# A change to a kernel

A Trainium2 kernel in raw Bass. Each change is traced through the code before it is run; then its result is given, and at the end why.

## The inputs

From the reference program:

~~~python
D_MODEL = 1024
BATCH = 1
SEQ = 512
DEPTH = 2
DEC_BATCH = 8
DEC_SEQ = 16
PAST_LEN = 512
CHUNK = 64
N_META = 16
N_MIXERS = 2
N_GLA = (DEPTH + 1) // 2
N_CONV = DEPTH // 2
GLA_HEADS = 4
GLA_DK = D_MODEL // 2 // GLA_HEADS
GLA_DV = D_MODEL // GLA_HEADS
GLA_HK = GLA_HEADS * GLA_DK
GLA_HV = GLA_HEADS * GLA_DV
GLA_GATE_RANK = 16
GLA_TAU = 16.0
GLA_IN = 2 * GLA_HK + 2 * GLA_HV + GLA_GATE_RANK
CONV_W = 3
D_FF = 2816
EPS = 1e-6
kernel_name = "hybrid_gla_shortconv_convffn_stream_step"
_drawn_inputs = setup_inputs
def setup_inputs(seed: int = 0) -> dict:
    key = jax.random.key(seed)
    ks = jax.random.split(key, 24)
    def nrm(k, shape, scale):
        return jax.random.normal(k, shape, jnp.float32) * scale
    D, F2 = D_MODEL, 2 * D_FF
    return {
        "x_prompt": nrm(ks[0], (BATCH, SEQ, D), 1.0),
        "x_sample": nrm(ks[1], (DEC_BATCH, DEC_SEQ, D), 1.0),
        "state_gla": nrm(ks[2], (N_GLA, DEC_BATCH, GLA_HEADS, GLA_DK, GLA_DV), 1.0),
        "cache_conv": nrm(ks[3], (N_CONV, DEC_BATCH, CONV_W - 1, D), 1.0),
        "cache_ffn": nrm(ks[4], (DEPTH, DEC_BATCH, CONV_W - 1, F2), 1.0),
        "meta": nrm(ks[5], (N_META, D), 1.0),
        "norm_mix": 1.0 + nrm(ks[6], (DEPTH, D), 0.05),
        "norm_ffn": 1.0 + nrm(ks[7], (DEPTH, D), 0.05),
        "norm_final": 1.0 + nrm(ks[8], (D,), 0.05),
        "gla_w_in": nrm(ks[9], (N_GLA, D, GLA_IN), D ** -0.5),
        "gla_w_gate_up": nrm(ks[10], (N_GLA, GLA_GATE_RANK, GLA_HK), GLA_GATE_RANK ** -0.5),
        "gla_b_gate": nrm(ks[11], (N_GLA, GLA_HK), 0.1),
        "gla_head_gain": 1.0 + nrm(ks[12], (N_GLA, GLA_HEADS, GLA_DV), 0.05),
        "gla_w_out": nrm(ks[13], (N_GLA, GLA_HV, D), GLA_HV ** -0.5),
        "sc_w_in": nrm(ks[14], (N_CONV, D, 3 * D), D ** -0.5),
        "sc_conv_w": nrm(ks[15], (N_CONV, CONV_W, D), CONV_W ** -0.5),
        "sc_w_out": nrm(ks[16], (N_CONV, D, D), D ** -0.5),
        "ffn_w_up": nrm(ks[17], (DEPTH, D, F2), D ** -0.5),
        "ffn_conv_w": nrm(ks[18], (DEPTH, CONV_W, F2), CONV_W ** -0.5),
        "ffn_conv_b": nrm(ks[19], (DEPTH, F2), 0.01),
        "ffn_w_down": nrm(ks[20], (DEPTH, D_FF, D), D_FF ** -0.5),
    }
def setup_inputs(seed=0):
    import zlib
    import numpy as np
    out = dict(_drawn_inputs(seed))
    spreads = {}
    factors = {'ffn_conv_b': 5.579}
    for name, (base, spread) in spreads.items():
        noise = np.random.default_rng([zlib.crc32(name.encode()), seed]).standard_normal(out[name].shape)
        drawn = base * np.exp(spread * noise) if base else spread * noise
        out[name] = __import__('jax').numpy.asarray(drawn.astype(out[name].dtype))
    for name, factor in factors.items():
        out[name] = (out[name] * factor).astype(out[name].dtype)
    return out
~~~

## The kernel

This version passes the check below. Parts that the changes do not touch are left out, as marked.

~~~python
import concourse.bass as bass
from concourse import mybir
F32 = mybir.dt.float32
F32R = mybir.dt.float32r
U8 = mybir.dt.uint8
I32 = mybir.dt.int32
ALU = mybir.AluOpType
ACT = mybir.ActivationFunctionType
AX = mybir.AxisListType
P = 128
D = 1024
KT = D // P
PROMPT = 16 + 512
SEQS, SLEN = 8, 16
SAMPLE = SEQS * SLEN
TOK = PROMPT + SAMPLE
HALF = TOK // 2
HP = PROMPT // 2
HEADS, DV = 4, 256
CH = 128
NCH = PROMPT // CH
TAIL = NCH * CH
FF = 2816
FT = FF // P
ZT = 2 * FT
PADDED = 2 + PROMPT + SEQS * (2 + SLEN)
SB = 2 + PROMPT
SW = 2 + SLEN
YN = PADDED - 2
LAST = PROMPT
ZW = LAST + (1 + SEQS) * SW
BANK = 512
RING = 4
TAU = 16.0
LEVELS = [1, 2, 4, 8, 16, 32, 64]
N_UNITS = 2 * HEADS + 16 + 8 + 2 * (ZT + FT) + 24 + 8
GROUPS = FT // 2
TRIPS = (GROUPS - 3) // 2
RING_TURNS = 3
POOL_OUT = 3
MIX_G = 4
C_NORM, C_BGATE, C_GAIN = 0, 40, 44
C_SCW, C_FFN = 52, 76
C_CCACHE = C_FFN + 2 * ZT * 4
C_EVEN = C_CCACHE + KT * 16
C_ODD, C_EPS, C_HALF_EPS = C_EVEN + 1, C_EVEN + 2, C_EVEN + 3
N_PAR = C_EVEN + 4
EPS = 1e-6
ROOT_ORDER = [("norm", 0)] + [("head_norm", h) for h in range(HEADS)] + [("norm", n) for n in range(1, 5)]
class SlotPlan:
    def __init__(self):
        self.used = [0] * RING
        self.next = 0
        self.steps = {}
    def straight(self, *names):
        for name in names:
            p = self.next % RING
            self.steps[name] = (p, self.used[p], 0)
            self.used[p] += 1
            self.next += 1
    def loop(self, names, trips):
        per = [0] * RING
        where = [(self.next + j) % RING for j in range(len(names))]
        for p in where:
            per[p] += 1
        seen = [0] * RING
        for name, p in zip(names, where):
            self.steps[name] = (p, self.used[p] + seen[p], per[p])
            seen[p] += 1
        for p in range(RING):
            self.used[p] += trips * per[p]
        self.next += len(names)
    def at(self, name, i=0):
        p, base, per = self.steps[name]
        return p, (base + per * i if per else base)
def plan_slots():
# ... lines 77 to 95 left out
    for layer in range(2):
# ... lines 97 to 109 left out
        for g in range(2):
            body += [("down", layer, g, m) for m in range(KT)] + [("z", layer, 2 + g, j) for j in range(4)]
        s.loop(body, TRIPS)
        s.straight(*[("down", layer, 8, m) for m in range(KT)])
        s.straight(*[("z", layer, 10, j) for j in range(4)])
        s.straight(*[("down", layer, 9, m) for m in range(KT)])
        s.straight(*[("down", layer, 10, m) for m in range(KT)])
    s.straight(("norm", 4))
    return s
def build(nc, x_in, w_in, wgd_in, wgu_in, par_in, reset_in, mask_in, s0_in, zc_in,
          y_out, sp_out, ss_out, zl_out, cl_out):
    slots = plan_slots()
    base = (nc.sbuf_base + 31) // 32 * 32
    at = [base]
    def sb(name, shape, dt=F32, offset=None, size=None):
        if offset is not None:
            return nc.alloc_sbuf_tensor_at(name, shape, dt, offset=offset)
        n = 4
        for d in shape[1:]:
            n *= d
        t = nc.alloc_sbuf_tensor_at(name, shape, dt, offset=at[0])
        at[0] += (n + 31) // 32 * 32
        return t
# ... lines 133 to 139 left out
    wh = sb("wh", [P, RING, 8, P], F32R)
    wl = sb("wl", [P, RING, 8, P], F32R)
    par = sb("par", [P, N_PAR])
    rstd = sb("rstd", [P, TOK])
    ones = sb("ones", [P, P])
# ... lines 145 to 155 left out
    AT = sb("AT", [P, HEADS, TOK])
    spare = at[0]
    osq = sb("osq", [P, 2, TOK])
# ... lines 159 to 176 left out
    osum = sb("osum", [P, TOK], offset=xh_at + 32768 + 2 * T4)
    kd = sb("kd", [P, 7, P], offset=b_at)
    chain = sb("chain", [P, 5, DV], offset=b_at + 3584)
    head_std = AT[:, 0, :]
# ... lines 181 to 183 left out
    gh = sb("gh", [P, 4, TOK], F32R)
    gl = sb("gl", [P, 4, TOK], F32R)
# ... lines 186 to 190 left out
    cg = sb("cg", [P, TOK])
# ... lines 192 to 194 left out
    sq = sb("sq", [P, KT, TOK])
# ... lines 196 to 201 left out
    ps = nc.alloc_psum_tensor("ps", [P, RING, 2 * BANK], F32)
# ... lines 203 to 207 left out
    sem = {n: nc.alloc_semaphore(n) for n in names}
    filled = [nc.alloc_semaphore(f"filled{i}") for i in range(RING)]
    freed = [nc.alloc_semaphore(f"freed{i}") for i in range(RING)]
    landed = [nc.alloc_semaphore(f"landed{i}") for i in range(RING)]
    x_in_s = [nc.alloc_semaphore(f"x_in{i}") for i in range(KT)]
    snew_stored = [nc.alloc_semaphore(f"snew_stored{i}") for i in range(2)]
    s0_in_s = [nc.alloc_semaphore(f"s0_in{i}") for i in range(2)]
    def two(ap):
        return ap.rearrange("p (h t) -> p h t", h=2)
    def slot(p, n=HALF):
        return ps[:, p, :].rearrange("p (h t) -> p h t", h=2)[:, :, 0:n]
    def blocks(ap, n):
        return ap.rearrange("p (n t) -> p n t", t=n)
    def later(ap, m):
        return blocks(ap, 2 * m)[:, :, m:2 * m]
    def norm_col(n, m):
        return par[:, C_NORM + 8 * n + m:C_NORM + 8 * n + m + 1]
    block = nc.Block()
    block.__enter__()
    @block.sync
    def _(sp):
        sp.dma_start(raw[:, 0, :, :], w_in[0]).then_inc(landed[0], 16)
        sp.dma_start(par[:, :], par_in).then_inc(sem["par_in"], 16)
        for k in range(KT):
            sp.dma_start(x[:, k, :], x_in[:, k, :]).then_inc(x_in_s[k], 16)
            if k == KT // 2 - 1:
                sp.dma_start(raw[:, 1, :, :], w_in[1]).then_inc(landed[1], 16)
        for j in (2, 3):
            sp.dma_start(raw[:, j, :, :], w_in[j]).then_inc(landed[j], 16)
        with sp.Fori(0, N_UNITS // RING - 1) as i:
            for j in range(RING):
                sp.wait_ge(sem["lo_done"], RING * i + j + 1)
                sp.dma_start(raw[:, j, :, :], w_in[bass.ds(RING * i + (RING + j), 1)]
                             .rearrange("u p m n -> p (u m) n")).then_inc(landed[j], 16)
    @block.gpsimd
    def _(pool):
        pool.memset(ones[:, :], 1.0)
        pool.memset(ident[:, :], 0.0)
        pool.drain()
        pool.affine_select(out=ident[:, :], in_=ident[:, :], compare_op=ALU.not_equal, fill=1.0, base=0,
                           pattern=[[-1, P]], channel_multiplier=1).then_inc(sem["consts"], 1)
        def low(j, done):
            pool.wait_ge(sem["hi_done"], done)
            pool.tensor_tensor(wl[:, j, :, :], raw[:, j, :, :], wh[:, j, :, :].bitcast(F32),
                               ALU.subtract).then_inc(sem["lo_done"], 1)
        pool.wait_ge(sem["lo_done"], 1)
        for j in range(1, RING):
            low(j, j + 1)
        before_out = 2 * HEADS // RING + 4
        with pool.Fori(0, before_out) as i:
            for j in range(RING):
                low(j, RING * i + (RING + j + 1))
        for k in range(KT):
            pool.wait_ge(sem["oh_done"], k + 1)
            pool.tensor_tensor(ol[:, k, :], qk[:, k, :], oh[:, k, :].bitcast(F32),
                               ALU.subtract).then_inc(sem["o_done"], 1)
        with pool.Fori(0, N_UNITS // RING - 1 - before_out) as i:
            for j in range(RING):
                low(j, RING * i + (RING * (1 + before_out) + j + 1))
        pool.wait_ge(sem["gained"], POOL_OUT)
        pool.wait_ge(sem["final_std"], 1)
        for m in range(KT - POOL_OUT, KT):
            pool.tensor_tensor(x[:, m, :], x[:, m, :], rstd[:, :], ALU.mult).then_inc(sem["pool_out"], 1)
    @block.tensor
    def _(pe):
        unit = [0]
        def open_slot(step, i=0):
            p, n = slots.at(step, i)
            if not (isinstance(n, int) and n == 0):
                pe.wait_ge(freed[p], n)
            return p
        def copied(step):
            p, n = slots.at(step)
            pe.wait_ge(freed[p], n + 1)
        def weights(n_ready):
            pe.wait_ge(sem["lo_done"], n_ready)
        def project(step, hi, lo, n_ready, ring, cut, i=0, release=1, before=None):
            p = open_slot(step, i)
            weights(n_ready)
            halves = ((0, 0, cut), (BANK, cut, TOK))
            for k in range(KT):
                if before:
                    before(k)
                for w, v in ((wh, hi), (wh, lo), (wl, hi)):
                    for c, a, z in halves:
# ... lines 293 to 295 left out
                        if k == 0 and w is wh and v is hi and c and release:
                            mm.then_inc(sem["units_used"], release)
            mm.then_inc(filled[p], 1)
        def project_down(step, f0, n_ready, rings, i=0, release=1, g_count=None):
            weights(n_ready)
            pe.wait_ge(sem["g_done"], g_count)
            for m in range(KT):
                p = open_slot(step(m), i)
                for f in range(2):
                    for w, v in ((wh, gh), (wh, gl), (wl, gh)):
                        for c, a in ((0, 0), (BANK, HALF)):
                            mm = pe.matmul(ps[:, p, c:c + HALF], w[:, rings[f], m, :], v[:, f0 + f, a:a + HALF],
                                           start=(f == 0 and w is wh and v is gh), stop=(f == 1 and w is wl))
                            if m == 0 and f == 0 and w is wh and v is gh and c:
                                mm.then_inc(sem["units_used"], release)
                mm.then_inc(filled[p], 1)
        def norm_sum(n):
            p = open_slot(("norm", n))
            pe.wait_ge(sem["sum_done"], n + 1)
            src = sq0 if n == 0 else sq
            for c, a in ((0, 0), (BANK, HALF)):
                mm = pe.matmul(ps[:, p, c:c + HALF], ones[:, :], src[:, 0, a:a + HALF], start=True, stop=True)
            mm.then_inc(filled[p], 1)
        n_unit = 0
        def x_ready(n):
            return lambda k: pe.wait_ge(sem["xs_lo"], KT * n + k + 1)
        def norm_amid(n):
            return lambda k: norm_sum(n) if k == KT // 2 else None
# ... lines 324 to 355 left out
            def queries(ap, a, z):
                return later(ap[:, a:z], LEVELS[lv - 1]) if lv else ap[:, a:z]
            def product(a, z):
                return pe.matmul(queries(ps[:, p, :], a, z), ks[:, a:a + P], queries(qs, a, z), start=True, stop=True)
# ... lines 360 to 366 left out
        def to_tokens(step, src):
            p = open_slot(step)
            for t, a in enumerate(starts):
                mm = pe.transpose(ps[:, p, t * P:(t + 1) * P], src[:, a:a + P], ident[:, :])
            mm.then_inc(filled[p], 1)
        def value(kind, h, e):
            nonlocal n_unit
            project((kind, h, e), xh, xl, n_unit + 1, n_unit % RING, HALF)
            n_unit += 1
        def transpose_v(h, e):
            copied(("v", h, e))
            to_tokens(("vT", h, e), stage[:, e, :])
        def transpose_k(h):
            pe.wait_ge(sem["lev_done"], 9 * h + 8)
            to_tokens(("kT", h), qk[:, 2 * h, :])
# ... lines 382 to 398 left out
        def update(h, j, n, lhsT, rhs):
            p, _ = slots.at(("U", h, j))
            return pe.matmul(ps[:, p, n * DV:(n + 1) * DV], lhsT, rhs, start=True, stop=True,
                             skip_group_check=True), p
        def head_norm(h):
            p = open_slot(("head_norm", h))
            pe.wait_ge(sem["osum_done"], h + 1)
            for c, a in ((0, 0), (BANK, HALF)):
                mm = pe.matmul(ps[:, p, c:c + HALF], ones[:, :], osum[:, a:a + HALF], start=True, stop=True)
            mm.then_inc(filled[p], 1)
# ... lines 409 to 442 left out
                def mm_o(a, z, lhsT, rhs, start, stop):
                    return pe.matmul(ps[:, p, a:z], lhsT, rhs, start=start, stop=stop, skip_group_check=True)
# ... lines 445 to 456 left out
        EARLY = 3
# ... lines 458 to 469 left out
        for m in range(EARLY):
            p, _ = slots.at(("w_out", m))
            for k in (KT - 2, KT - 1):
                pe.wait_ge(sem["o_done"], k + 1)
                for w, v in ((wh, oh), (wh, ol), (wl, oh)):
                    for c, a in ((0, 0), (BANK, HALF)):
                        mm = pe.matmul(ps[:, p, c:c + HALF], w[:, (n_unit + m) % RING, k, :], v[:, k, a:a + HALF],
                                       start=False, stop=(k == KT - 1 and w is wl))
                        if m and k == KT - 2 and c and w is wh and v is oh:
                            mm.then_inc(sem["units_used"], 1)
            mm.then_inc(filled[p], 1)
        n_unit += EARLY
        for m in range(EARLY, KT):
            project(("w_out", m), oh, ol, n_unit + 1, n_unit % RING, HALF)
            n_unit += 1
        g_before = 0
        for layer in range(2):
            if layer == 1:
# ... lines 488 to 500 left out
                g_before += 2 * MIX_G
            def z_units(g, i=0, release=1, norm=None):
                nonlocal n_unit
                for j in range(4):
                    u = n_unit + j
                    project(("z", layer, g, j), xh, xl, 12 * i + (u + 1), u % RING, HP, i=i,
                            release=release if j == 0 else 1,
                            before=(x_ready(norm), norm_amid(norm))[j] if norm is not None and j < 2 else None)
                n_unit += 4
            def down_units(g, count, i=0, release=1):
                nonlocal n_unit
                u = n_unit
                project_down(lambda m: ("down", layer, g, m), 2 * (g % 2), 12 * i + (u + 2),
                             [u % RING, (u + 1) % RING], i=i, release=release, g_count=count)
                n_unit += 2
# ... lines 516 to 519 left out
                    down_units(g, 4 * i + (g_before + 2 * g + 2), i=i)
                    z_units(2 + g, i=i, release=2)
            n_unit += 12 * (TRIPS - 1)
            down_units(8, g_before + 18)
            z_units(10, release=2)
            down_units(9, g_before + 20)
            down_units(10, g_before + 22, release=2)
            g_before += FT
        norm_sum(4)
        assert n_unit == N_UNITS
    @block.vector
    def _(dve):
        def take(step, i=0):
            p, n = slots.at(step, i)
            dve.wait_ge(filled[p], n + 1)
            return p
        def split_low(n, m):
            dve.wait_ge(sem["xs_hi"], KT * min(n, 3) + m + 1)
            dve.scalar_tensor_tensor(out=xl[:, m, :], in0=x[:, m, :], scalar=norm_col(n, m),
                                     in1=xh[:, m, :].bitcast(F32), op0=ALU.mult,
                                     op1=ALU.subtract).then_inc(sem["xs_lo"], 1)
        def add_square(n, m):
            if m == 0:
                return
            dve.wait_ge(sem["sq_done"], KT * n + m + 1)
            if m > 1:
                dve.drain()
            total, src = (sq0 if n == 0 else sq)[:, 0, :], (sq0 if n == 0 else sq)[:, m, :]
            ins = dve.tensor_tensor(total, total, src, ALU.add)
            if m == KT - 1:
                ins.then_inc(sem["sum_done"], 1)
        def inverse_root(n_root, step, r, v, d):
            p = take(step)
            dve.wait_ge(sem["log_done"], n_root + 1)
            dve.tensor_scalar(two(v), slot(p), -0.5 / d, par[:, C_HALF_EPS:C_HALF_EPS + 1], ALU.mult,
                              ALU.add).then_inc(freed[p], 1)
            dve.wait_ge(sem["root_done"], n_root + 1)
            dve.drain()
            dve.tensor_tensor(v, v, r, ALU.mult)
            dve.drain()
            dve.tensor_tensor(v, v, r, ALU.mult)
            dve.drain()
            dve.scalar_tensor_tensor(out=r, in0=v, scalar=1.5, in1=r, op0=ALU.add, op1=ALU.mult)
            dve.drain()
        def invert_std(n):
            inverse_root(ROOT_ORDER.index(("norm", n)), ("norm", n), rstd[:, :], osq[:, 1, :] if n == 0 else cg[:, :], D)
        def update_x(steps, n):
            for m in range(KT):
                p = take(steps(m))
                dve.tensor_tensor(two(x[:, m, :]), slot(p), two(x[:, m, :]), ALU.add).then_inc(freed[p], 1)
                if m:
                    if n < 4:
                        split_low(n, m - 1)
                    if n in (1, 4):
                        add_square(n, m - 1)
            if n < 4:
                split_low(n, KT - 1)
            for m in [KT - 1] if n in (1, 4) else range(KT):
                add_square(n, m)
        dve.wait_ge(sem["hi_done"], 1)
        dve.tensor_tensor(wl[:, 0, :, :], raw[:, 0, :, :], wh[:, 0, :, :].bitcast(F32),
                          ALU.subtract).then_inc(sem["lo_done"], 1)
        dve.wait_ge(sem["par_in"], 16)
        for m in range(KT):
# ... lines 584 to 594 left out
        def take_kq(h):
            p = take(("k", h))
            dve.tensor_tensor(two(qk[:, 2 * h, :]), slot(p), two(rstd[:, :]), ALU.mult).then_inc(freed[p], 1)
            p = take(("q", h))
            dve.scalar_tensor_tensor(out=two(qk[:, 2 * h + 1, :]), in0=slot(p), scalar=float(P) ** -0.5,
                                     in1=two(rstd[:, :]), op0=ALU.mult, op1=ALU.mult).then_inc(freed[p], 1)
        take_kq(0)
        p = take("gate_down")
        dve.tensor_tensor(two(gd[:, :]), slot(p)[0:32], two(rstd[0:32, :]), ALU.mult).then_inc(freed[p], 1)
        for h in range(HEADS):
            p = take(("gate_up", h))
            dve.tensor_scalar(two(pre[:, h, :]), slot(p), par[:, C_BGATE + h:C_BGATE + h + 1], None,
                              ALU.add).then_inc(freed[p], 1)
        take_kq(1)
        dve.wait_ge(sem["soft_done"], 1)
# ... lines 610 to 617 left out
        def width(t):
            return TOK if LEVELS[t] < SLEN else TAIL
        def distance(h, t):
# ... lines 621 to 627 left out
            for a, z, m in ((0, TAIL, CH), (TAIL, TOK, SLEN)):
                bb = blocks(b[:, h, a:z], m)
                ref = bb[:, :, m - 1:m].to_broadcast([P, (z - a) // m, m])
                last = dve.tensor_tensor(blocks(dE[:, t % 2, a:z], m), ref, bb, ALU.subtract)
            last.then_inc(sem["d_done"], 1)
        def decayed(h, t):
            dve.wait_ge(sem["e_done"], 9 * h + t + 1)
            k, q = qk[:, 2 * h, :], qk[:, 2 * h + 1, :]
            if t < 7:
                m, w = LEVELS[t], width(t)
                for src, part in ((k, slice(0, m)), (q, slice(m, 2 * m))):
                    last = dve.tensor_tensor(blocks(lev[:, t % 2, 0:w], 2 * m)[:, :, part],
                                             blocks(dE[:, t % 2, 0:w], 2 * m)[:, :, part],
                                             blocks(src[:, 0:w], 2 * m)[:, :, part], ALU.mult)
            else:
                src = k if t == 7 else q
                last = dve.tensor_tensor(src, src, dE[:, t % 2, :], ALU.mult)
            last.then_inc(sem["lev_done"], 1)
        def keep(h, lv):
            p = take(("A", h, lv))
            if lv == 0:
                out, m, src = AT[:, h, :], mask[:, 0, :], ps[:, p, 0:TOK]
            else:
                out, m, src = (later(a[:, 0:width(lv - 1)], LEVELS[lv - 1])
                               for a in (AT[:, h, :], mask[:, lv, :], ps[:, p, :]))
            dve.copy_predicated(out, m, src).then_inc(freed[p], 1)
        def take_value(kind, h, e):
            if kind == "v" and h:
                dve.wait_ge(sem["r_silu"], 2 * (h - 1) + e + 1)
            if kind == "r":
                take(("vT", h, e))
            p = take((kind, h, e))
            dve.tensor_tensor(two(stage[:, e, :]), slot(p), two(rstd[:, :]), ALU.mult).then_inc(freed[p], 1)
        for h in range(HEADS):
            dve.memset(AT[:, h, :], 0.0)
# ... lines 663 to 675 left out
                keep(h, 2 * n + 1)
                if n < 3:
                    distance(h, 2 * n + 3)
                decayed(h, 2 * n + 2)
            dve.drain()
        def finish(h):
            inverse_root(ROOT_ORDER.index(("head_norm", h)), ("head_norm", h), head_std, osum[:, :], DV)
            for e in range(2):
                dve.tensor_tensor(qk[:, 2 * h + e, :], o32[:, e, :], head_std,
                                  ALU.mult).then_inc(sem["o_scaled"], 1)
        dve.wait_ge(sem["dec_done"], HEADS)
        for h in range(HEADS):
            if h:
# ... lines 689 to 692 left out
            for c in range(1, NCH):
# ... lines 694 to 696 left out
                if c == NCH - 1:
                    ins.then_inc(freed[p], 1)
                dve.drain()
            dve.wait_ge(s0_in_s[h % 2], 16 * (h // 2 + 1))
            if h >= 2:
                dve.wait_ge(snew_stored[h % 2], 16)
            for s in range(SEQS):
# ... lines 704 to 709 left out
                if n == 3:
                    ins.then_inc(freed[p], 1)
            p = take(("U", h, 3))
            dve.scalar_tensor_tensor(out=chain[:, 4, :], in0=chain[:, 3, :], scalar=dec[:, h, 4:5],
                                     in1=ps[:, p, 0:DV], op0=ALU.mult, op1=ALU.add).then_inc(freed[p], 1)
            if h:
                finish(h - 1)
            for e in range(2):
# ... lines 718 to 721 left out
                dve.scalar_tensor_tensor(out=o32[:, e, :], in0=ps[:, p, 0:TOK],
                                         scalar=par[:, C_GAIN + 2 * h + e:C_GAIN + 2 * h + e + 1],
                                         in1=sr[:, 2 * h + e, :], op0=ALU.mult,
                                         op1=ALU.mult).then_inc(freed[p], 1)
            dve.tensor_tensor(osum[:, :], osq[:, 0, :], osq[:, 1, :], ALU.add).then_inc(sem["osum_done"], 1)
        finish(HEADS - 1)
        dve.drain()
# ... lines 729 to 731 left out
        def convolve(src, out, w_col, bias):
            dve.tensor_scalar(out, src[:, 0:YN], w_col(0), w_col(3) if bias else None, ALU.mult,
                              ALU.add if bias else ALU.bypass)
            for j in (1, 2):
                dve.drain()
                last = dve.scalar_tensor_tensor(out=out, in0=src[:, j:j + YN], scalar=w_col(j), in1=out,
                                                op0=ALU.mult, op1=ALU.add)
            return last
        def gate_hidden(gate, f):
            up = y[:, 1, :]
            dve.tensor_tensor(hh[:, 0:PROMPT], gate[0][:, 0:PROMPT], up[:, 0:PROMPT], ALU.mult)
            dve.tensor_tensor(blocks(hh[:, PROMPT:TOK], SLEN), gate[1],
                              blocks(up[:, SB:PADDED], SW)[:, :, 0:SLEN], ALU.mult)
            dve.drain()
            dve.tensor_copy(gh[:, f, :], hh[:, :])
            dve.drain()
            dve.tensor_tensor(gl[:, f, :], hh[:, :], gh[:, f, :].bitcast(F32),
                              ALU.subtract).then_inc(sem["g_done"], 1)
        def take_padded(p, zi, factor, cut):
            if cut == HP:
                dve.tensor_tensor(zp[:, zi, 2:SB].rearrange("p (h t) -> p h t", h=2), slot(p, HP),
                                  factor[:, 0:PROMPT].rearrange("p (h t) -> p h t", h=2), ALU.mult)
            else:
                dve.tensor_tensor(zp[:, zi, 2:2 + cut], ps[:, p, 0:cut], factor[:, 0:cut], ALU.mult)
                dve.tensor_tensor(zp[:, zi, 2 + cut:SB], ps[:, p, BANK:BANK + PROMPT - cut],
                                  factor[:, cut:PROMPT], ALU.mult)
            a = BANK + PROMPT - cut
            dve.tensor_tensor(blocks(zp[:, zi, SB:PADDED], SW)[:, :, 2:SW], blocks(ps[:, p, a:a + SAMPLE], SLEN),
                              blocks(factor[:, PROMPT:TOK], SLEN), ALU.mult).then_inc(freed[p], 1)
        def z_unit(step, layer, z, j, i=0):
            zz = z + layer * ZT
            p = take(step, i)
            if not (isinstance(z, int) and zz < 4):
                dve.wait_ge(sem["zl_saved"], zz - 3)
            take_padded(p, j, rstd, HP)
            dve.drain()
            dve.wait_ge(sem["pads_in"], zz + 1)
            def col(c):
                return par[:, bass.ds(zz * 4 + (C_FFN + c), 1)]
            convolve(zp[:, j, :], y[:, j % 2, 0:YN], col, True).then_inc(sem["y_done"], 1)
        def group(layer, g, z0, i=0, f_count=None, late=True):
            for j in range(4):
                z_unit(("z", layer, g, j), layer, z0 + j, j, i)
                if j == 1 or j == 3 and not late:
                    gate_z(g, j, f_count)
        def gate_z(g, j, f_count):
            dve.drain()
            dve.wait_ge(sem["gate_silu"], f_count + (j + 1) // 2)
            gate_hidden((sg[:, :], blocks(sg[:, SB:PADDED], SW)[:, :, 0:SLEN]), 2 * (g % 2) + j // 2)
        def down(layer, g, i=0, late=None):
            for m in range(KT):
                if m == 2 and late:
                    late()
                p = take(("down", layer, g, m), i)
                dve.tensor_tensor(two(x[:, m, :]), slot(p), two(x[:, m, :]), ALU.add).then_inc(freed[p], 1)
            dve.drain()
        def gate_mix(E):
            dve.drain()
            gate_hidden((bg[:, E % 2, :], blocks(bg[:, E % 2, PROMPT:TOK], SLEN)), E % 4)
        def mixer():
            dve.wait_ge(sem["zl_saved"], ZT)
            for g in range(MIX_G + 1):
                if g < MIX_G:
                    for e in range(2):
                        E = 2 * g + e
                        dve.drain()
                        p = take(("mix", g, 3 * e))
                        dve.tensor_tensor(two(bg[:, e, :]), slot(p), two(rstd[:, :]),
                                          ALU.mult).then_inc(freed[p], 1)
                        p = take(("mix", g, 3 * e + 1))
                        dve.tensor_tensor(two(cg[:, :]), slot(p), two(rstd[:, :]), ALU.mult).then_inc(freed[p], 1)
                        dve.drain()
                        dve.tensor_tensor(cg[:, :], cg[:, :], rstd[:, :], ALU.mult)
# ... lines 805 to 816 left out
                if 1 <= g < MIX_G:
                    for m in range(KT):
                        if m == 2:
                            gate_mix(2 * g + 1)
                        p = take(("mix_out", g - 1, m))
                        dve.tensor_tensor(two(x[:, m, :]), slot(p), two(x[:, m, :]), ALU.add).then_inc(freed[p], 1)
                    dve.drain()
            update_x(lambda m: ("mix_out", MIX_G - 1, m), 3)
        for layer in range(2):
# ... lines 826 to 835 left out
                    count = 4 * i + (f0 + 2 + 2 * g)
                    down(layer, g, i, lambda: gate_z(1 + g, 3, count))
                    group(layer, 2 + g, 8 * i + (8 + 4 * g), i, count + 2)
            down(layer, 8, late=lambda: gate_z(9, 3, f0 + 18))
            group(layer, 10, 40, f_count=f0 + 20)
            down(layer, 9, late=lambda: gate_z(10, 3, f0 + 20))
            update_x(lambda m: ("down", layer, 10, m), n + 1)
            if layer == 0:
                invert_std(2)
        invert_std(4)
        dve.drain().then_inc(sem["final_std"], 1)
        for m in range(KT - POOL_OUT):
            dve.scalar_tensor_tensor(out=x[:, m, :], in0=x[:, m, :], scalar=norm_col(4, m), in1=rstd[:, :],
                                     op0=ALU.mult, op1=ALU.mult).then_inc(sem["out_done"], 1)
    @block.scalar
    def _(act):
        def take(step, i=0):
            p, n = slots.at(step, i)
            act.wait_ge(filled[p], n + 1)
            return p
        def copied(step):
            p, n = slots.at(step)
            act.wait_ge(freed[p], n + 1)
        def split_high(n, m):
            act.activation(xh[:, m, :], x[:, m, :], ACT.Copy, scale=norm_col(n, m)).then_inc(sem["xs_hi"], 1)
        def square(n, m):
            act.activation((sq0 if n == 0 else sq)[:, m, :], x[:, m, :], ACT.Square).then_inc(sem["sq_done"], 1)
        def root(step, r, d):
            act.activation(tiny[:, :], ones[:, 0:1], ACT.Ln)
            p = take(step)
            act.activation(two(r), slot(p), ACT.Ln, scale=1.0 / d,
                           bias=par[:, C_EPS:C_EPS + 1]).then_inc(sem["log_done"], 1)
            act.drain()
            act.activation(r, r, ACT.Exp, scale=-0.5).then_inc(sem["root_done"], 1)
        def norm_root(n):
            root(("norm", n), rstd[:, :], D)
        def head_root(h):
            root(("head_norm", h), head_std, DV)
        def split_out(h):
            for e in range(2):
                act.wait_ge(sem["o_scaled"], 2 * h + e + 1)
                act.activation(oh[:, 2 * h + e, :], qk[:, 2 * h + e, :],
                               ACT.Copy).then_inc(sem["oh_done"], 1)
        def norm_inputs(steps, n, u=None):
            for m in range(KT):
                copied(steps(m))
                if n < 4:
                    split_high(n, m)
                square(n, m)
                if n == 4 and m >= KT - POOL_OUT:
                    act.drain()
                    act.activation(x[:, m, :], x[:, m, :], ACT.Copy, scale=norm_col(4, m)).then_inc(sem["gained"], 1)
                if u is not None:
                    high(u + m)
        def high(u, i=0):
            if isinstance(u, int) and u >= N_UNITS:
                return
            j = u % RING
            act.wait_ge(landed[j], 16 * RING_TURNS * i + 16 * (u // RING + 1))
            if u >= RING:
                act.wait_ge(sem["units_used"], RING * RING_TURNS * i + (u - RING + 1))
            act.activation(wh[:, j, :, :], raw[:, j, :, :], ACT.Copy).then_inc(sem["hi_done"], 1)
        high(0)
        act.wait_ge(sem["consts"], 1)
# ... lines 900 to 924 left out
        act.drain()
        act.activation(soft[:, :, :], soft[:, :, :], ACT.Ln, bias=1.0).then_inc(sem["soft_done"], 1)
        for u in range(6, 2 * HEADS + RING):
            high(u)
# ... lines 929 to 942 left out
        def v_to_tokens(h, e):
            p = take(("vT", h, e))
            c = (2 * h + e) * P
            act.copy(v_tok[:, :, c:c + P], blocks(ps[:, p, 0:6 * P], P)).then_inc(freed[p], 1)
        def k_to_tokens(h):
            p = take(("kT", h))
            act.copy(kd[:, 0:5, :], blocks(ps[:, p, 0:5 * P], P))
            for odd in range(2):
                last = act.activation(kd[:, 5 + odd, :], ps[:, p, 5 * P:6 * P], ACT.Copy,
                                      scale=par[:, C_EVEN + odd:C_EVEN + odd + 1])
            last.then_inc(freed[p], 1)
        def gate_r(h, e):
            copied(("r", h, e))
            act.activation(sr[:, 2 * h + e, :], stage[:, e, :], ACT.Silu).then_inc(sem["r_silu"], 1)
# ... lines 957 to 981 left out
        def load_states(h):
            act.dma_start(s0[:, h % 2, :, :], s0_in[:, h, :, :]).then_inc(s0_in_s[h % 2], 16)
# ... lines 984 to 1017 left out
        def pads(z, j, layer):
            zz = z + layer * ZT
            act.copy(blocks(zp[:, j, SB:PADDED], SW)[:, :, 0:2],
                     zc[:, bass.ds(zz, 1), :].rearrange("p z (s w) -> p (z s) w", w=2)
                     ).then_inc(sem["pads_in"], 1)
        def z_unit(z, j, layer, more=True):
            zz = z + layer * ZT
            act.wait_ge(sem["y_done"], zz + 1)
            act.copy(zl[:, bass.ds(zz, 1), :].rearrange("p z (s w) -> p (z s) w", w=2),
                     blocks(zp[:, j, LAST:ZW], SW)[:, :, 0:2]).then_inc(sem["zl_saved"], 1)
        def gate(f_count):
            act.wait_ge(sem["g_done"], f_count[1])
            act.activation(sg[:, 0:YN], y[:, 0, 0:YN], ACT.Silu).then_inc(sem["gate_silu"], 1)
        act.wait_ge(sem["zc_in"], 16)
        g_before = 0
        for layer in range(2):
            if layer == 1:
# ... lines 1035 to 1046 left out
                for g in range(MIX_G):
                    for e in range(2):
                        E = 2 * g + e
# ... lines 1050 to 1075 left out
            def z_group(z0, f, more, i=0):
                nonlocal unit
                for j in range(4):
                    z_unit(z0 + j, j, layer)
                    if j % 2 == 0:
                        gate((None, f + j // 2))
                    if more:
                        pads(z0 + j + 4, j, layer)
                    high(unit, i)
                    unit += 1
            def down_units(i=0):
                nonlocal unit
                high(unit, i)
                high(unit + 1, i)
                unit += 2
# ... lines 1091 to 1106 left out
            unit += 12 * (TRIPS - 1)
            down_units()
            z_group(ZT - 4, g_before + FT - 2, False)
            down_units()
            act.drain()
            g_before += FT
        norm_inputs(lambda m: ("down", 1, GROUPS - 1, m), 4)
        act.dma_start(zl_out[:, ZT:, :], zl[:, ZT:, :]).then_inc(sem["tables_out"], 16)
        norm_root(4)
        act.wait_ge(sem["tables_out"], 48)
    @block.sync
    def _(sp):
        for m in range(KT):
            if m < KT - POOL_OUT:
                sp.wait_ge(sem["out_done"], m + 1)
            else:
                sp.wait_ge(sem["pool_out"], m - (KT - POOL_OUT) + 1)
            sp.dma_start(y_out[:, m, :], x[:, m, :]).then_inc(sem["written"], 16)
        sp.wait_ge(sem["written"], 16 * KT)
    block.__exit__(None, None, None)
def _units(w, cols):
    return [w[:, c:c + P].reshape(KT, P, P).transpose(1, 0, 2) for c in cols]
def _down_units(w, f):
    return [w[P * t:P * (t + 1), :].reshape(P, KT, P) for t in f]
def _weights(gla_w_in, gla_w_out, sc_w_in, sc_w_out, up, down):
    import numpy as np
    units = []
# ... lines 1134 to 1138 left out
    def ffn(layer):
        def z(g):
            return _units(up[layer], [P * f + FF * half for f in (2 * g, 2 * g + 1) for half in range(2)])
        def d(g):
            return _down_units(down[layer], (2 * g, 2 * g + 1))
        out = z(0) + z(1)
        for g in range(2, GROUPS):
            out += d(g - 2) + z(g)
        return out + d(GROUPS - 2) + d(GROUPS - 1)
    def mix_z(g):
        return _units(sc_w_in, [P * e + D * part for e in (2 * g, 2 * g + 1) for part in range(3)])
# ... lines 1150 to 1155 left out
def _tiles(a):
    return a.T.reshape(-1, P, a.shape[0]).transpose(1, 0, 2)
def _masks():
    import numpy as np
    out = np.zeros((P, 8, TOK), np.uint8)
    for start, n in [(c * CH, CH) for c in range(NCH)] + [(TAIL, 16), (PROMPT, SAMPLE)]:
        s, t = np.arange(n)[:, None], np.arange(n)[None, :]
        out[:n, 0, start:start + n] = s == t
        for lv, m in enumerate(LEVELS):
            if m < SLEN or n == CH and start < TAIL:
                out[:n, lv + 1, start:start + n] = (s // (2 * m) == t // (2 * m)) & (s % (2 * m) < m) & (t % (2 * m) >= m)
    return out.reshape(P, -1).view(np.int32)
def kernel(**inputs):
# ... lines 1169 to 1174 left out
    par = np.zeros((P, N_PAR), np.float32)
# ... lines 1176 to 1203 left out
    for name, v in ins.items():
        arrays[name] = np.ascontiguousarray(v)
        args.append(nc.dram_tensor(name, v.shape, mb.dt.from_np(v.dtype), kind="ExternalInput").ap())
    for name, shape in outs.items():
        args.append(nc.dram_tensor(name, shape, mb.dt.float32, kind="ExternalOutput").ap())
# ... lines 1209 to 1220 left out
~~~

## The check

Each version is built for the chip and then run in the instruction-level simulator with its race detector on. The run must end, and the outputs must be finite and agree with the reference within bounds. A version can fail by a data race, a semaphore race, a deadlock, NaN or inf, wrong values, a read of memory that it has not written, or a refusal by the build. The simulator fills memory that was never written with NaN and refuses most reads of bytes that still belong to an earlier tile. The race detector takes semaphore waits and drains, with what follows from them, as order. Queue order serves between TensorE's matmuls and transposes, except in the row-tile case below; on another engine it does not order a compute instruction's write after an earlier compute instruction's read, whatever the distance. It also counts as data races, when nothing orders them, two engines on one PSUM bank and 32-partition quadrant, reads included; two matmuls from different row tiles of one tiling mode into one bank and quadrant; and two Pool instructions in which different Q7 cores both read or both write the same 16 partitions, the cores being counted from each operand's start partition. A wait on an engine's compute instruction covers its earlier compute instructions. Most reads of SBUF or PSUM bytes last written under another tensor's name are refused, padding included.

## Change 1, to the kernel above

~~~diff
--- before.py
+++ after.py
@@ -46,7 +46,7 @@
 C_ODD, C_EPS, C_HALF_EPS = C_EVEN + 1, C_EVEN + 2, C_EVEN + 3
 N_PAR = C_EVEN + 4
 EPS = 1e-6
-ROOT_ORDER = [("norm", 0)] + [("head_norm", h) for h in range(HEADS)] + [("norm", n) for n in range(1, 5)]
+ROOT_ORDER = [("norm", 0)] + [("head_norm", h) for h in range(HEADS)] + [("norm", n) for n in range(1, 4)] + [("last_norm", c) for c in range(2)]
 class SlotPlan:
     def __init__(self):
         self.used = [0] * RING
@@ -113,8 +113,10 @@
         s.straight(*[("down", layer, 8, m) for m in range(KT)])
         s.straight(*[("z", layer, 10, j) for j in range(4)])
         s.straight(*[("down", layer, 9, m) for m in range(KT)])
-        s.straight(*[("down", layer, 10, m) for m in range(KT)])
-    s.straight(("norm", 4))
+        if layer == 0:
+            s.straight(*[("down", layer, 10, m) for m in range(KT)])
+    s.straight(*[("last", 0, m) for m in range(KT)], *[("last", 1, m) for m in range(KT // 2)], ("last_norm", 0),
+               *[("last", 1, m) for m in range(KT // 2, KT)], ("last_norm", 1))
     return s
 def build(nc, x_in, w_in, wgd_in, wgu_in, par_in, reset_in, mask_in, s0_in, zc_in,
           y_out, sp_out, ss_out, zl_out, cl_out):
@@ -220,6 +222,10 @@
         return ap.rearrange("p (n t) -> p n t", t=n)
     def later(ap, m):
         return blocks(ap, 2 * m)[:, :, m:2 * m]
+    def half(c):
+        return slice(c * HALF, (c + 1) * HALF)
+    def bank(p, c):
+        return ps[:, p, c * BANK:c * BANK + HALF]
     def norm_col(n, m):
         return par[:, C_NORM + 8 * n + m:C_NORM + 8 * n + m + 1]
     block = nc.Block()
@@ -264,10 +270,12 @@
         with pool.Fori(0, N_UNITS // RING - 1 - before_out) as i:
             for j in range(RING):
                 low(j, RING * i + (RING * (1 + before_out) + j + 1))
-        pool.wait_ge(sem["gained"], POOL_OUT)
-        pool.wait_ge(sem["final_std"], 1)
-        for m in range(KT - POOL_OUT, KT):
-            pool.tensor_tensor(x[:, m, :], x[:, m, :], rstd[:, :], ALU.mult).then_inc(sem["pool_out"], 1)
+        for c in range(2):
+            pool.wait_ge(sem["gained"], POOL_OUT * (c + 1))
+            pool.wait_ge(sem["final_std"], c + 1)
+            for m in range(KT - POOL_OUT, KT):
+                pool.tensor_tensor(x[:, m, half(c)], x[:, m, half(c)], rstd[:, half(c)],
+                                   ALU.mult).then_inc(sem["pool_out"], 1)
     @block.tensor
     def _(pe):
         unit = [0]
@@ -523,9 +531,27 @@
             down_units(8, g_before + 18)
             z_units(10, release=2)
             down_units(9, g_before + 20)
-            down_units(10, g_before + 22, release=2)
+            if layer == 0:
+                down_units(10, g_before + 22, release=2)
             g_before += FT
-        norm_sum(4)
+        def last_norm(c):
+            p = open_slot(("last_norm", c))
+            pe.wait_ge(sem["sum_done"], 5 + c)
+            pe.matmul(bank(p, c), ones[:, :], sq[:, 0, half(c)], start=True, stop=True).then_inc(filled[p], 1)
+        weights(N_UNITS)
+        pe.wait_ge(sem["g_done"], g_before)
+        for c in range(2):
+            for m in range(KT):
+                p = open_slot(("last", c, m))
+                for f in range(2):
+                    for w, v in ((wh, gh), (wh, gl), (wl, gh)):
+                        mm = pe.matmul(bank(p, c), w[:, (n_unit + f) % RING, m, :], v[:, f, half(c)],
+                                       start=(f == 0 and w is wh and v is gh), stop=(f == 1 and w is wl))
+                mm.then_inc(filled[p], 1)
+                if c and m == KT // 2 - 1:
+                    last_norm(0)
+        last_norm(1)
+        n_unit += 2
         assert n_unit == N_UNITS
     @block.vector
     def _(dve):
@@ -534,7 +560,7 @@
             dve.wait_ge(filled[p], n + 1)
             return p
         def split_low(n, m):
-            dve.wait_ge(sem["xs_hi"], KT * min(n, 3) + m + 1)
+            dve.wait_ge(sem["xs_hi"], KT * n + m + 1)
             dve.scalar_tensor_tensor(out=xl[:, m, :], in0=x[:, m, :], scalar=norm_col(n, m),
                                      in1=xh[:, m, :].bitcast(F32), op0=ALU.mult,
                                      op1=ALU.subtract).then_inc(sem["xs_lo"], 1)
@@ -548,10 +574,11 @@
             ins = dve.tensor_tensor(total, total, src, ALU.add)
             if m == KT - 1:
                 ins.then_inc(sem["sum_done"], 1)
-        def inverse_root(n_root, step, r, v, d):
+        def inverse_root(n_root, step, r, v, d, c=None):
             p = take(step)
             dve.wait_ge(sem["log_done"], n_root + 1)
-            dve.tensor_scalar(two(v), slot(p), -0.5 / d, par[:, C_HALF_EPS:C_HALF_EPS + 1], ALU.mult,
+            out, src = (two(v), slot(p)) if c is None else (v, bank(p, c))
+            dve.tensor_scalar(out, src, -0.5 / d, par[:, C_HALF_EPS:C_HALF_EPS + 1], ALU.mult,
                               ALU.add).then_inc(freed[p], 1)
             dve.wait_ge(sem["root_done"], n_root + 1)
             dve.drain()
@@ -568,13 +595,11 @@
                 p = take(steps(m))
                 dve.tensor_tensor(two(x[:, m, :]), slot(p), two(x[:, m, :]), ALU.add).then_inc(freed[p], 1)
                 if m:
-                    if n < 4:
-                        split_low(n, m - 1)
-                    if n in (1, 4):
+                    split_low(n, m - 1)
+                    if n == 1:
                         add_square(n, m - 1)
-            if n < 4:
-                split_low(n, KT - 1)
-            for m in [KT - 1] if n in (1, 4) else range(KT):
+            split_low(n, KT - 1)
+            for m in [KT - 1] if n == 1 else range(KT):
                 add_square(n, m)
         dve.wait_ge(sem["hi_done"], 1)
         dve.tensor_tensor(wl[:, 0, :, :], raw[:, 0, :, :], wh[:, 0, :, :].bitcast(F32),
@@ -839,14 +864,29 @@
             down(layer, 8, late=lambda: gate_z(9, 3, f0 + 18))
             group(layer, 10, 40, f_count=f0 + 20)
             down(layer, 9, late=lambda: gate_z(10, 3, f0 + 20))
-            update_x(lambda m: ("down", layer, 10, m), n + 1)
             if layer == 0:
+                update_x(lambda m: ("down", 0, 10, m), 2)
                 invert_std(2)
-        invert_std(4)
-        dve.drain().then_inc(sem["final_std"], 1)
-        for m in range(KT - POOL_OUT):
-            dve.scalar_tensor_tensor(out=x[:, m, :], in0=x[:, m, :], scalar=norm_col(4, m), in1=rstd[:, :],
-                                     op0=ALU.mult, op1=ALU.mult).then_inc(sem["out_done"], 1)
+        def add_last_square(c, m):
+            dve.wait_ge(sem["sq_done"], KT * (4 + c) + m + 1)
+            if m > 1:
+                dve.drain()
+            total = sq[:, 0, half(c)]
+            return dve.tensor_tensor(total, total, sq[:, m, half(c)], ALU.add)
+        for c in range(2):
+            for m in range(KT):
+                p = take(("last", c, m))
+                dve.tensor_tensor(x[:, m, half(c)], bank(p, c), x[:, m, half(c)], ALU.add).then_inc(freed[p], 1)
+                if m > 1:
+                    add_last_square(c, m - 1)
+            add_last_square(c, KT - 1).then_inc(sem["sum_done"], 1)
+        for c in range(2):
+            inverse_root(ROOT_ORDER.index(("last_norm", c)), ("last_norm", c), rstd[:, half(c)], cg[:, half(c)], D, c)
+            dve.drain().then_inc(sem["final_std"], 1)
+            for m in range(KT - POOL_OUT):
+                dve.scalar_tensor_tensor(out=x[:, m, half(c)], in0=x[:, m, half(c)], scalar=norm_col(4, m),
+                                         in1=rstd[:, half(c)], op0=ALU.mult,
+                                         op1=ALU.mult).then_inc(sem["out_done"], 1)
     @block.scalar
     def _(act):
         def take(step, i=0):
@@ -860,10 +900,11 @@
             act.activation(xh[:, m, :], x[:, m, :], ACT.Copy, scale=norm_col(n, m)).then_inc(sem["xs_hi"], 1)
         def square(n, m):
             act.activation((sq0 if n == 0 else sq)[:, m, :], x[:, m, :], ACT.Square).then_inc(sem["sq_done"], 1)
-        def root(step, r, d):
+        def root(step, r, d, c=None):
             act.activation(tiny[:, :], ones[:, 0:1], ACT.Ln)
             p = take(step)
-            act.activation(two(r), slot(p), ACT.Ln, scale=1.0 / d,
+            out, src = (two(r), slot(p)) if c is None else (r, bank(p, c))
+            act.activation(out, src, ACT.Ln, scale=1.0 / d,
                            bias=par[:, C_EPS:C_EPS + 1]).then_inc(sem["log_done"], 1)
             act.drain()
             act.activation(r, r, ACT.Exp, scale=-0.5).then_inc(sem["root_done"], 1)
@@ -879,12 +920,8 @@
         def norm_inputs(steps, n, u=None):
             for m in range(KT):
                 copied(steps(m))
-                if n < 4:
-                    split_high(n, m)
+                split_high(n, m)
                 square(n, m)
-                if n == 4 and m >= KT - POOL_OUT:
-                    act.drain()
-                    act.activation(x[:, m, :], x[:, m, :], ACT.Copy, scale=norm_col(4, m)).then_inc(sem["gained"], 1)
                 if u is not None:
                     high(u + m)
         def high(u, i=0):
@@ -1110,19 +1147,37 @@
             down_units()
             act.drain()
             g_before += FT
-        norm_inputs(lambda m: ("down", 1, GROUPS - 1, m), 4)
         act.dma_start(zl_out[:, ZT:, :], zl[:, ZT:, :]).then_inc(sem["tables_out"], 16)
-        norm_root(4)
+        def last_squares(c, tiles):
+            for m in tiles:
+                copied(("last", c, m))
+                act.activation(sq[:, m, half(c)], x[:, m, half(c)], ACT.Square).then_inc(sem["sq_done"], 1)
+        def gain(c):
+            act.drain()
+            for m in range(KT - POOL_OUT, KT):
+                act.activation(x[:, m, half(c)], x[:, m, half(c)], ACT.Copy,
+                               scale=norm_col(4, m)).then_inc(sem["gained"], 1)
+        def last_root(c):
+            root(("last_norm", c), rstd[:, half(c)], D, c)
+        last_squares(0, range(KT))
+        gain(0)
+        last_squares(1, range(KT // 2))
+        last_root(0)
+        last_squares(1, range(KT // 2, KT))
+        last_root(1)
+        gain(1)
         act.wait_ge(sem["tables_out"], 48)
     @block.sync
     def _(sp):
-        for m in range(KT):
-            if m < KT - POOL_OUT:
-                sp.wait_ge(sem["out_done"], m + 1)
-            else:
-                sp.wait_ge(sem["pool_out"], m - (KT - POOL_OUT) + 1)
-            sp.dma_start(y_out[:, m, :], x[:, m, :]).then_inc(sem["written"], 16)
-        sp.wait_ge(sem["written"], 16 * KT)
+        by_dve = KT - POOL_OUT
+        for c in range(2):
+            for a, z in ((0, 2), (2, 4), (4, by_dve), (by_dve, by_dve + 2), (by_dve + 2, KT)):
+                if z <= by_dve:
+                    sp.wait_ge(sem["out_done"], by_dve * c + z)
+                else:
+                    sp.wait_ge(sem["pool_out"], POOL_OUT * c + z - by_dve)
+                sp.dma_start(y_out[:, a:z, half(c)], x[:, a:z, half(c)]).then_inc(sem["written"], 16)
+        sp.wait_ge(sem["written"], 16 * 10)
     block.__exit__(None, None, None)
 def _units(w, cols):
     return [w[:, c:c + P].reshape(KT, P, P).transpose(1, 0, 2) for c in cols]
~~~

### Trace

1. The hunks, in order.
 - `ROOT_ORDER`: ("norm", 4) is replaced by ("last_norm", 0) and ("last_norm", 1), at indices 8 and 9.
 - `plan_slots`: the layer-1 ("down", 1, 10, m) steps and ("norm", 4) go. Eighteen straight steps come: last 0 (m 0..7), last 1 (m 0..3), last_norm 0, last 1 (m 4..7), last_norm 1.
 - Helpers `half(c)` (328 columns) and `bank(p, c)` (one PSUM bank of a slot).
 - Pool tail: two rounds over tiles 5..7, on `gained`, `final_std`, `pool_out`.
 - PE tail: layer 1 skips `down_units(10)`. Per-half matmuls into `bank(p, c)`, with `last_norm(0)` issued inside the second half.
 - DVE: `split_low` loses `min`, `inverse_root` gains `c`, `update_x` drops the n = 4 cases; new add, square and finish loops.
 - ACT: `root` gains `c`, `norm_inputs` is simplified; new `last_squares`, `gain`, `last_root`.
 - Final sync block: ten stores of half tiles.

2. Root and square counts. Do the shifted indices still match? Roots before the tail are norm 0, four head norms and norms 1..3, which is 8. `log_done` is awaited at `n_root + 1`, so 9 and 10; ACT issues `last_root(0)` and then `last_root(1)`. Norms 0..3 give 32 squares, and `KT * (4 + c) + m + 1`, called with m 1..7, runs 34..40 and 42..48, in ACT's issue order. `sum_done` has 4 before the tail; PE waits for 5 + c, and DVE increments once per half. These agree.

3. `split_low`. The printed calls of `update_x` in the new version pass 3 and 2, so `KT * n + m + 1` equals the old `KT * min(n, 3) + m + 1` for them. No value changes for n up to 3.

4. Weight units. N_UNITS = 8 + 16 + 8 + 2·66 + 24 + 8 = 196. The tail waits for `lo_done` at 196 and uses units 194 and 195, by `(n_unit + f) % RING`; `n_unit += 2` then meets the assert. `g_done` is awaited at `g_before` after `g_before += FT`, with FT = 22, the same total as the old `g_before + 22`. `gh` index f = 0, 1 is 2·(10 % 2) + f. The removed `release=2` covered the second unit of down 9 and the first of down 10. Without it, `units_used` ends at 193. The greatest demand in `high` is u - RING + 1 with u = 195, which is 192. Nothing waits for the missing increments.

5. Ring slots. Four slots exist, and each straight step takes the next one. Call the slot of ("last", 0, 0) a. Offsets and slots:
 - last 0, m 0..7: offsets 0..7, slots a, a+1, a+2, a+3, then the same again.
 - last 1, m 0..3: offsets 8..11, slots a..a+3.
 - last_norm 0: offset 12, slot a.
 - last 1, m 4, 5, 6: offsets 13..15, slots a+1, a+2, a+3.
 - last 1, m 7: offset 16, slot a again.
 - last_norm 1: offset 17, slot a+1.
 If last_norm 0 is use number N of slot a, then `slots.at(("last", 1, 7))` gives (a, N + 1).

6. First trips. PE opens last 0, m 0: `pe.wait_ge(freed[p], n)`. DVE takes it, adds into `x[:, 0, half(0)]` and increments `freed`. ACT passes `copied(("last", 0, 0))` and squares. At m = 2 DVE calls `add_last_square(0, 1)`, waiting for 34 squares; ACT needs only the adds of m 0 and 1 for that, both issued earlier on DVE. At m = 7 the same holds with m 6. The closing `add_last_square(0, 7)` needs square 40, which needs the freed add of m 7, already issued. `sum_done` reaches 5. No cycle here.

7. Middle trip. For c = 1, PE fills m 0..3 and runs `last_norm(0)` in slot a. `open_slot` there needs last 1, m 0 freed by DVE; that add is reached, since DVE is in its c = 1 loop. `sum_done` is 5, so the norm matmul runs and `filled[a]` reaches N + 1. ACT, after `last_squares(0)`, `gain(0)` and the first four squares of half 1, enters `last_root(0)`: Ln, then drain, then Exp. It increments `log_done` and `root_done`, but never `freed`.

8. Last trip: who frees last_norm 0 before last 1, m 7 needs slot a? PE fills m 4, 5, 6 in a+1..a+3 and reaches `open_slot(("last", 1, 7))`, which waits `freed[a]` >= N + 1. The only printed increment for last_norm 0 is in `inverse_root`: `dve.tensor_scalar(out, src, ...).then_inc(freed[p], 1)`. DVE calls that in its second `for c in range(2)` loop, after the first loop has finished both halves.

9. DVE meanwhile. In the first loop with c = 1 it takes m 4, 5, 6 and adds squares up to 5, since ACT continues into `last_squares(1, range(KT // 2, KT))` after `last_root(0)`. At m = 7 it runs `take(("last", 1, 7))`, which waits `filled[a]` >= N + 2. That increment belongs to PE's m 7 matmuls, which sit behind the wait of step 8. DVE's queue cannot pass its wait: the Trainium skill's page on the PSUM buffer calls the VectorE queue strict FIFO.

10. Could another `freed[a]` increment fill the gap? Earlier uses of the slot are counted by the plan, and each new last step is freed by one DVE add. At this point the last of them on slot a, last 1 m 0, has brought the count to N. No other engine increments `freed` in the tail. The separate banks do not help: last_norm 0 uses bank 0 of slot a and last 1 m 7 uses bank 1, but `freed` is per slot.

11. Data hazards elsewhere, briefly. `gain(0)` drains before overwriting `x[:, 5..7, half(0)]`, so ACT's square reads are finished; Pool waits for `gained` and `final_std`. DVE's c = 1 sums touch `sq[:, 0, half(1)]` while PE reads `half(0)`: disjoint bytes. `rstd[:, half(0)]` is rewritten by ACT only after `filled` of last_norm 0, which follows `sum_done` 5, a DVE instruction behind all earlier reads of `rstd` by DVE. ACT and DVE read the norm bank in turn, through `log_done`. The stores total 10, matching `16 * 10`. None of these yields a fault.

12. Weighing. The cycle is PE (m 7 waits for the slot of last_norm 0), DVE `inverse_root` for last_norm 0 (behind `take` of m 7), and PE m 7. It uses fixed queue positions and fixed counts, so it should occur on every schedule, before any output tile can be scaled by the final norm. The forecast is a hang in the last down projection, with PE and DVE waiting on each other.

Verdict before the run: it deadlocks (chance of passing: 3 in 100).

### Result

The version deadlocked.

~~~text
DeadlockException: Deadlock detected!
simulate(): machine quiescent with 25 timeline(s) still parked — deadlock:
  core 0 I-11093: parked on SemWait { wait: SyncWait { sync_type: semaphore, id: 147, ant_name: Some("freed1"), wait_mode: sem_ge_imm, wait_value: Some(111), wait_reg: None }, receive_overhead_ns: 8 }
  core 0 I-11107: parked on SemWait { wait: SyncWait { sync_type: semaphore, id: 136, ant_name: Some("out_done"), wait_mode: sem_ge_imm, wait_value: Some(2), wait_reg: None }, receive_overhead_ns: 0 }
  core 0 I-245: parked on SemWait { wait: SyncWait { sync_type: semaphore, id: 139, ant_name: Some("final_std"), wait_mode: sem_ge_imm, wait_value: Some(1), wait_reg: None }, receive_overhead_ns: 35 }
  core 0 I-7349: parked on SemWait { wait: SyncWait { sync_type: semaphore, id: 147, ant_name: Some("freed1"), wait_mode: sem_ge_imm, wait_value: Some(110), wait_reg: None }, receive_overhead_ns: 29 }
[cut]
~~~

## Trying a fix

Step 8 found this fault. With `a` = 1, `freed1` >= 110 is PE's `open_slot` for ("last", 1, 7) and `freed1` >= 111 is ACT's `copied` for it; `final_std` 1 and `out_done` 2 are Pool and SP waiting downstream. One norm must leave that tile's slot.

~~~diff
--- before.py
+++ after.py
@@ -116,6 +116,6 @@
         if layer == 0:
             s.straight(*[("down", layer, 10, m) for m in range(KT)])
-    s.straight(*[("last", 0, m) for m in range(KT)], *[("last", 1, m) for m in range(KT // 2)], ("last_norm", 0),
-               *[("last", 1, m) for m in range(KT // 2, KT)], ("last_norm", 1))
+    s.straight(*[("last", 0, m) for m in range(KT)], *[("last", 1, m) for m in range(KT // 2 + 1)], ("last_norm", 0),
+               *[("last", 1, m) for m in range(KT // 2 + 1, KT)], ("last_norm", 1))
     return s
 def build(nc, x_in, w_in, wgd_in, wgu_in, par_in, reset_in, mask_in, s0_in, zc_in,
@@ -549,5 +549,5 @@
                                        start=(f == 0 and w is wh and v is gh), stop=(f == 1 and w is wl))
                 mm.then_inc(filled[p], 1)
-                if c and m == KT // 2 - 1:
+                if c and m == KT // 2:
                     last_norm(0)
         last_norm(1)
~~~

Now m 4 takes slot a and `last_norm` 0 takes a+1, so m 7 waits only for the add of m 4. `last_norm` 1 reuses a+1, but DVE frees that in its finish loop, after both halves' adds and without needing `last_norm` 1. ACT's four squares before `last_root(0)` suffice for DVE to pass m 4. Plan and PE order still agree. The remaining risk is a race in the finish code, which the hang kept from running; none is visible. Chance of passing: 88 in 100.

The patched version passed the check.

The pass confirms that moving the first norm sum one ring step on lets the tail run to its end, in the simulator; the patched version was not run on a chip. The patch cures the fault. It adds one wait: `last_norm` 1 shares the slot of `last_norm` 0, so its matmul also waits for DVE's read of the first sum. Reading that sum inside DVE's add loop would be another place to mend.

## Why change 1 failed

The rule comes from the code: a slot's release must not sit behind a take, on the same queue, that needs the next use of that slot. Before the change nothing reused the slot of ("norm", 4), since that step was the last of the plan, and DVE's `inverse_root` for it followed every take of the last down group.

The Trainium skill's PSUM page makes the VectorE queue strict FIFO, so a chip would hang too (not run).

The trace in hindsight. The forecast was right, and by the real cause. Step 8 decided it, with step 9 closing the cycle.

Step 4, "`units_used` ends at 193", rested on left-out release lines. The wait of 192 for unit 195 must cover unit 191's reads, so the count should reach 192 only when unit 192 starts, and likely ends at 192. By the same count the removed `release=2`, issued at the start of down 10, covered both units of down 9, not the second of down 9 and the first of down 10 as step 4 says. A count of 192 still meets the greatest demand, so the conclusion holds.

The patched version bears out step 11 on the halves, the gains and the ten stores, for the simulator only. The trace named no second fault, and the run showed none.

To carry over. When a consumer's read of a ring slot is moved to after a loop, check whether a step inside that loop reuses the slot: here the fourth step after the norm sum needed a release that stood behind that step's own take.
